# Two-layer trunk: SwiGLU FFNs around an SSM, attention and spatial-gating mixer

A Trainium2 kernel in Tile, and a series of changes to it. Each change is traced through the code, then its result is given.

The kernel runs two layers on 256 tokens, held as two 128-token tiles `h[t]`; each layer is a gated FFN, a mixer with SSM, attention and spatial-gating branches, and a second gated FFN. Weights stream as 128 x 1024 blocks through the `raw` ring, and ScalarE and VectorE split each into an F32R high part and a low part for three TensorE products per slice. Python generators hold the evacuation work: every `pump` in a matmul loop counts down their pauses and writes the next piece of each task that is due, and `finish` writes a task to its end where its result is needed. Activations share twelve `b4` and six `b2` SBUF slots, and PSUM is shared as five `acc` and three `tr` banks. Tile derives all semaphores from the reads and writes, so the written order of the pieces decides which slot can be released before which tile needs it.

## The inputs

The reference program's inputs, by name, type and shape:

~~~text
x: float32 [1, 256, 1024]
ffn1_pre_g: float32 [2, 1024]
ffn1_w_gu: float32 [2, 1024, 5632]
ffn1_w_down: float32 [2, 2816, 1024]
ffn1_post_g: float32 [2, 1024]
mix_pre_g: float32 [2, 1024]
w_in: float32 [2, 1024, 10768]
conv_w: float32 [2, 4, 1536]
conv_b: float32 [2, 1536]
dt_bias: float32 [2, 16]
a_log: float32 [2, 16]
d_skip: float32 [2, 16]
ssm_norm_g: float32 [2, 1024]
sgu_ln_g: float32 [2, 1024]
sgu_ln_b: float32 [2, 1024]
sgu_w: float32 [2, 8, 128, 128]
sgu_b: float32 [2, 8, 128]
p_attn: float32 [2, 1024, 1024]
p_ssm: float32 [2, 1024, 1024]
p_sgu: float32 [2, 1024, 1024]
w_out: float32 [2, 1024, 1024]
mix_post_g: float32 [2, 1024]
ffn2_pre_g: float32 [2, 1024]
ffn2_w_gu: float32 [2, 1024, 5632]
ffn2_w_down: float32 [2, 2816, 1024]
ffn2_post_g: float32 [2, 1024]
~~~

## The kernel

This version passes the check below.

~~~python
from contextlib import ExitStack
import numpy as np
import concourse.bass as bass
import concourse.tile as tile
from concourse import mybir
from concourse._compat import with_exitstack
F32 = mybir.dt.float32
BF16 = mybir.dt.bfloat16
F32R = mybir.dt.float32r
AF = mybir.ActivationFunctionType
ALU = mybir.AluOpType
AX = mybir.AxisListType
P = 128
L = 2
S = 256
NT = S // P
D = 1024
KD = D // P
FF = 2816
KF = FF // P
NH = 8
HD = 128
SH = 16
SP = 64
SG = 2
CT = 12
EPS = 1e-6
NEG = -1e30
C_GELU = 0.7978845608028654
A_GELU = 0.044715
FCH = [512] * 5 + [256]
C_ID, C_TRI, C_MASK, C_DIST, C_FOLD, C_SEL, C_N = 0, 128, 256, 384, 640, 656, 664
G_F1, G_MX, G_F2, G_SSM, G_CW, G_CB, G_N = 0, 8, 16, 24, 32, 80, 92
RAW, SPLIT, HOLD, START, NEAR, PACE = 6, 11, 6, 2, 1, 0
B4, B2 = 12, 6
ACC, TR = 5, 3
W = {'gw': 6.5, 'tr': 0, 'parts': 0, 'sq': 1.3, 'lead': 3.9, 'sq2': 5.2, 'hh': 5.2, 'x0': 0.65, 'cv': 5.2, 'cs': 6.5, 'xs': 0, 'dt1': 2.6, 'dt2': 0, 'dt3': 5.2, 'cb': 2.6, 'w1': 1.3, 'w2': 5.2, 'ys': 3.9, 'qk': 3.9, 'vv': 0, 'qs': 0, 'ex': 0, 'p1': 10.4, 'p2': 0, 'p3': 3.9, 'ge': 0, 'ln': 10.4, 'sv': 0, 'yc': 9.1, 'mg': 3.9}
@with_exitstack
def trunk(ctx, tc, a):
    nc = tc.nc
    V, A, G, T = nc.vector, nc.scalar, nc.gpsimd, nc.tensor
    cst = ctx.enter_context(tc.tile_pool(name="cst", bufs=1))
    ring = ctx.enter_context(tc.tile_pool(name="ring", bufs=1))
    big = ctx.enter_context(tc.tile_pool(name="big", bufs=1))
    sm = ctx.enter_context(tc.tile_pool(name="sm", bufs=2))
    psum = ctx.enter_context(tc.tile_pool(name="psum", bufs=1, space=bass.MemoryType.PSUM))
    ctx.enter_context(tc.manual_schedule())
    def b4(name, shape=(P, 1024), dt=F32):
        return big.tile(list(shape), dt, name=name, tag="b4", bufs=B4)
    def b2(name, shape=(P, 512), dt=F32):
        return big.tile(list(shape), dt, name=name, tag="b2", bufs=B2)
    def acc(name):
        return psum.tile([P, 512], F32, name=name, tag="acc", bufs=ACC)
    def accs(name):
        slots = {}
        def dst(key, t):
            if (key, t) not in slots:
                slots[key, t] = acc(name)
            return slots[key, t]
        return slots, dst
    def tr(name):
        return psum.tile([P, 512], F32, name=name, tag="tr", bufs=TR)
    def small(name, n, dt=F32, bufs=2):
        return sm.tile([P, n], dt, name=name, tag=name, bufs=bufs)
    con = cst.tile([P, C_N], F32, name="con")
    par = cst.tile([P, L, G_N], F32, name="par")
    h = [cst.tile([P, D], F32, name=f"h{t}") for t in range(NT)]
    ident, tri, mask = (con[:, o:o + P] for o in (C_ID, C_TRI, C_MASK))
    alibi = [con[:, C_DIST + P:C_FOLD], con[:, C_DIST:C_FOLD]]
    hpar = cst.tile([P, L, 3, SH], F32, name="hpar")
    ones = cst.tile([P, P], F32, name="ones")
    V.memset(ones, 1.0)
    nhalf = cst.tile([P, 1], F32, name="nhalf")
    G.memset(nhalf, -0.5)
    fold = con[:2 * SH, C_FOLD:C_FOLD + SH]
    sel = cst.tile([P, 8], F32R, name="sel")
    def row(name, l, width=D):
        t = b4(f"row_{name}{l}")
        src = a[name]
        nc.sync.dma_start(t[:, :width], bass.AP(tensor=src.tensor, offset=src.offset + l * width,
                                                  ap=[[0, P], [1, width]]))
        return t
    tasks = []
    def spawn(g, wait=0):
        e = [g, wait, False]
        tasks.append(e)
        return e
    def step(e):
        try:
            e[1] = next(e[0]) or 0
        except StopIteration:
            e[2] = True
            tasks.remove(e)
    def tick(us):
        for e in list(tasks):
            if e[2]:
                continue
            e[1] -= us
            if e[1] <= 0:
                step(e)
    def finish(*es):
        for e in es:
            while not e[2]:
                step(e)
    blocks = []
    for l in range(L):
        for n in range(44):
            blocks.append(a["gu1"][l, n])
        for n in range(KF):
            blocks.append(a["dn1"][l, n])
        for n in range(84 + 32):
            blocks.append(a["mix"][l, n])
        for n in range(44):
            blocks.append(a["gu2"][l, n])
        for n in range(KF):
            blocks.append(a["dn2"][l, n])
    NB = len(blocks)
    raws, parts = {}, {}
    todo = []
    def load(i):
        if i < NB:
            raws[i] = ring.tile([P, 1024], F32, name="raw", tag="raw", bufs=RAW)
            nc.sync.dma_start(raws[i], blocks[i])
    def open_first():
        hi, lo = (ring.tile([P, 1024], F32R, name=n, tag=n, bufs=SPLIT) for n in ("whi", "wlo"))
        w = raws.pop(0)
        for o in (0, 512):
            c = slice(o, o + 512)
            A.copy(hi[:, c], w[:, c])
            V.tensor_tensor(lo[:, c], w[:, c], hi[:, c].bitcast(F32), op=ALU.subtract)
            parts[0] = (hi, lo)
            yield 0
        load(RAW)
    def split(i):
        if i >= NB:
            return
        hi = ring.tile([P, 1024], F32R, name="whi", tag="whi", bufs=SPLIT)
        lo = ring.tile([P, 1024], F32R, name="wlo", tag="wlo", bufs=SPLIT)
        w = raws.pop(i)
        A.copy(hi, w)
        V.tensor_tensor(lo, w, hi.bitcast(F32), op=ALU.subtract)
        parts[i] = (hi, lo)
        load(i + RAW)
    def done(i):
        del parts[i]
        todo.append(i + SPLIT)
    def need(i):
        while i not in parts:
            split(todo.pop(0))
    lead = [0]
    chains = [0]
    clock, paced = [0.0], [-9.0]
    def pump(us):
        clock[0] += us
        tick(us)
        if todo and clock[0] - paced[0] >= PACE and (chains[0] == 0 or todo[0] - lead[0] <= NEAR):
            paced[0] = clock[0]
            split(todo.pop(0))
    pos = [0]
    def unit(i, t, items, xh, xl, dst):
        hi, lo = parts[i]
        for k, off, n, key, first, last in items:
            o = dst(key, t)[:, :n]
            T.matmul(o, xh(k, t), hi[:, off:off + n], start=first, stop=False)
            T.matmul(o, xh(k, t), lo[:, off:off + n], start=False, stop=False)
            T.matmul(o, xl(k, t), hi[:, off:off + n], start=False, stop=last)
    def gemm(items, xh, xl, dst, head=0, tail=0, on_done=None, ends=False):
        n = len(items)
        i0 = pos[0]
        pos[0] += n
        order = [(j, t, items[j]) for j in range(head, n - tail) for t in range(NT)]
        def by_tile(lo, hi, ends=False):
            keys = sorted({it[3] for j in range(lo, hi) for it in items[j]})
            out = []
            for t in range(NT):
                if t == 0 or ends:
                    out += [(j, t, [it for it in items[j] if it[3] == key]) for key in keys for j in range(lo, hi)]
                else:
                    out += [(j, t, items[j]) for j in range(lo, hi)]
            return [p for p in out if p[2]]
        order = by_tile(0, head) + order + by_tile(n - tail, n, ends)
        final = {j: n_ for n_, (j, _, _) in enumerate(order)}
        for n_, (j, t, part) in enumerate(order):
            need(i0 + j)
            lead[0] = max(lead[0], i0 + j)
            unit(i0 + j, t, part, xh, xl, dst)
            if final[j] == n_:
                done(i0 + j)
            if on_done is not None:
                for it in part:
                    if it[5]:
                        on_done(it[3], t)
            pump(len(part) * 0.65 * part[0][2] / 512)
    def gemm_w(n, x, name, out):
        i0 = pos[0]
        pos[0] += n
        for j in range(n):
            i = i0 + j
            need(i)
            lead[0] = max(lead[0], i)
            hi, lo = parts[i]
            o = acc(name)
            for k in range(KD):
                c = slice(k * P, (k + 1) * P)
                xk = x.all[:, k].rearrange("p a t -> p (a t)")
                first, last = k == 0, k == KD - 1
                pair = [(o, hi, xk, first, last), (o[:, :S], lo, xk[:, :S], False, False)]
                for dst, w, m, a, z in (pair[::-1] if last else pair):
                    T.matmul(dst, w[:, c], m, start=a, stop=z)
                if last:
                    done(i)
                    out[j] = o
                if k % 4 == 3:
                    pump(1.39)
    def chunk(key, kt=KD, n=512):
        per = 1024 // n
        return [[(b * per + j, j * n, n, key, b * per + j == 0, b * per + j == kt - 1) for j in range(per)]
                for b in range(kt // per)]
    def rsqrt(ss, name, scale, eps=EPS, coef=1.0):
        ss = list(ss)
        v = small(name + "v", 1)
        G.tensor_scalar(v, ss[0], scale / coef ** 2, eps / coef ** 2, op0=ALU.mult, op1=ALU.add)
        if len(ss) > 1:
            G.tensor_scalar(v, ss[1], scale / coef ** 2, v, op0=ALU.mult, op1=ALU.add)
        r = small(name, 1, bufs=4)
        G.tensor_tensor(r, v, nhalf, op=ALU.pow)
        return r
    def sumsq(src, name):
        ss = small(name, 1, bufs=4)
        junk = b2("junk", (P, src.shape[-1]), BF16)
        A.activation(junk, src, AF.Square, accum_out=ss)
        return ss
    def halves(ps, hi, lo):
        p3 = ps.rearrange("p (k t) -> p k t", k=4)
        A.copy(hi, p3)
        V.tensor_tensor(lo, p3, hi.bitcast(F32), op=ALU.subtract)
    def to_parts(src, hi, lo, gcol=None, scale=None, cut=((0, 4), (4, 8)), gap=W["parts"], made=None):
        for k0, k1 in cut:
            m = k1 - k0
            ps = tr("xtr")
            for k in range(k0, k1):
                T.transpose(ps[:, (k - k0) * P:(k - k0 + 1) * P], src[:, k * P:(k + 1) * P], ident)
            ps = ps[:, :m * P]
            if gcol is None:
                o_h, o_l = (x[:, k0:k1, :] for x in (hi, lo))
                p3 = ps.rearrange("p (k t) -> p k t", k=m)
                if scale is None:
                    A.copy(o_h, p3)
                    V.tensor_tensor(o_l, p3, o_h.bitcast(F32), op=ALU.subtract)
                else:
                    A.activation(o_h, p3, AF.Copy, scale=scale)
                    V.scalar_tensor_tensor(o_l, p3, scale, o_h.bitcast(F32), op0=ALU.mult, op1=ALU.subtract)
            else:
                o_h, o_l = (x[:, k0:k1, :] for x in (hi, lo))
                xg = b2("xg", (P, m, P))
                V.tensor_tensor(xg, ps.rearrange("p (k t) -> p k t", k=m),
                                gcol[:, k0:k1, None].to_broadcast([P, m, P]), op=ALU.mult)
                A.copy(o_h, xg)
                V.tensor_tensor(o_l, xg, o_h.bitcast(F32), op=ALU.subtract)
            if made is not None:
                made.update(range(k0, k1))
            yield gap
    class XT:
        def __init__(self, name):
            self.hi, self.lo = {}, {}
            self.name = name
        def new(self, t):
            self.hi[t] = b4(f"{self.name}h{t}", (P, KD, P), F32R)
            self.lo[t] = b4(f"{self.name}l{t}", (P, KD, P), F32R)
            return self.hi[t], self.lo[t]
        def h(self, k, t):
            return self.hi[t][:, k, :]
        def l(self, k, t):
            return self.lo[t][:, k, :]
    class XW:
        def __init__(self):
            self.all = None
        def new(self, t):
            if self.all is None:
                self.all = big.tile([P, KD, 2 * NT, P], F32R, name="xw", tag="xw", bufs=1)
            return self.all[:, :, t, :], self.all[:, :, NT + t, :]
        def h(self, k, t):
            return self.all[:, k, t, :]
        def l(self, k, t):
            return self.all[:, k, NT + t, :]
    def pre(t, x, r2, gcol, cut, made):
        yield from to_parts(h[t], *x.new(t), gcol=gcol, cut=cut, gap=2.0, made=made)
        yield W["sq"]
        r2[t] = rsqrt([sumsq(h[t], "s2")], "r2", 1.0 / D)
    class After:
        def __init__(self, slots, nxt, factor=1.0):
            self.factor = factor
            nxt = (nxt[0](), *nxt[1:])
            self.slots, self.nxt, self.ready, self.tasks = slots, nxt, set(), {}
        def __call__(self, key, t):
            self.ready.add((key, t))
            if t not in self.tasks:
                self.tasks[t] = spawn(self.run(t, *self.nxt))
        def run(self, t, grow, coef, x, r2, gcol, out):
            ss, pg = [], []
            for q in range(2):
                while (q, t) not in self.ready:
                    yield 0
                ss.append(sumsq(self.slots[q, t], "s1"))
                g = b2("pg")
                V.tensor_tensor(g, self.slots[q, t], grow[:, q * 512:q * 512 + 512], op=ALU.mult)
                pg.append(g)
                if q == 1:
                    chains[0] += 1
            r = rsqrt(ss, "r1", 1.0 / (D * self.factor ** 2), coef=coef / self.factor)
            ends = out is not None and t == NT - 1
            wide = 256 if ends else 512
            for n, o in enumerate(range(0, D, wide)):
                c, g = slice(o, o + wide), pg[o // 512][:, o % 512:o % 512 + wide]
                if ends and n == 0:
                    A.activation(g, g, AF.Copy, scale=r)
                    G.tensor_tensor(h[t][:, c], g, h[t][:, c], op=ALU.add)
                else:
                    V.scalar_tensor_tensor(h[t][:, c], g, r, h[t][:, c], op0=ALU.mult, op1=ALU.add)
                if out is not None and not ends:
                    nc.sync.dma_start(out[t * P:(t + 1) * P, c], h[t][:, c])
            if ends:
                for q, o in ((nc.sync, 256), (nc.scalar, 512), (nc.sync, 768), (nc.scalar, 0)):
                    q.dma_start(out[t * P:(t + 1) * P, o:o + 256], h[t][:, o:o + 256])
            if out is None:
                yield W["lead"]
                yield from to_parts(h[t], *x.new(t), gcol=gcol)
            chains[0] -= 1
            if out is None:
                yield W["sq2"]
                r2[t] = rsqrt([sumsq(h[t], "s2")], "r2", 1.0 / D)
    def ffn(x, r2, nxt, head=HOLD):
        hT = {}
        es = {}
        def evac(c, t, g, u, w):
            s = b2("silu")
            A.activation(s[:, :w], g[:, :w], AF.Silu, scale=r2[t])
            while u() is None:
                yield 0
            hh = b2("hh")
            V.scalar_tensor_tensor(hh[:, :w], u()[:, :w], r2[t], s[:, :w], op0=ALU.mult, op1=ALU.mult)
            yield W["hh"]
            n = w // P
            pt = tr("htr")
            for j in range(n):
                T.transpose(pt[:, j * P:(j + 1) * P], hh[:, j * P:(j + 1) * P], ident)
            if c not in hT:
                new = b4 if n > 2 else b2
                hT[c] = (new("hTh", (P, NT, n, P), F32R), new("hTl", (P, NT, n, P), F32R))
            hi, lo = (z[:, t] for z in hT[c])
            p3 = pt[:, :w].rearrange("p (k t) -> p k t", k=n)
            A.copy(hi, p3)
            V.tensor_tensor(lo, p3, hi.bitcast(F32), op=ALU.subtract)
        def gated(c, w):
            slots, dst = accs("gu")
            full = {}
            def on_done(key, t):
                if key == 0:
                    es[c, t] = spawn(evac(c, t, slots[0, t], lambda: full.get(t), w))
                else:
                    full[t] = slots[1, t]
            gemm(chunk(0, n=w) + chunk(1, n=w), x.h, x.l, dst, head=head if c == 0 else 0, on_done=on_done)
        for c, w in enumerate(FCH):
            gated(c, w)
        items = [[(k, 512 * j, 512, j, k == 0, k == KF - 1) for j in range(2)] for k in range(KF)]
        def hx(i):
            def get(k, t):
                finish(es[k // 4, t])
                return hT[k // 4][i][:, t, k % 4, :]
            return get
        slots, dst = accs("dn")
        after = After(slots, nxt)
        gemm(items, hx(0), hx(1), dst, tail=HOLD, on_done=after, ends=nxt[-1] is not None)
        return after.tasks
    def dt_weights(l):
        raw = small("dtraw", KD * SH, bufs=1)
        nc.sync.dma_start(raw, a["wdt"][l])
        yield 26.0
        w = small("dtw", KD * 2 * SH, F32R, 1).rearrange("p (k n) -> p k n", k=KD)
        r3 = raw.rearrange("p (k n) -> p k n", k=KD)
        V.tensor_copy(w[:, :, :SH], r3)
        V.tensor_tensor(w[:, :, SH:], r3, w[:, :, :SH].bitcast(F32), op=ALU.subtract)
        wdt[l] = w
    wdt = {}
    def spatial_weights(l):
        ws = b4("wsp", (P, 8, P))
        nc.sync.dma_start(ws, a["sgw"][l].rearrange("g j i -> j g i"))
        sb = b4("sgub", (P, 8, P))
        src = a["sgu_b"]
        nc.sync.dma_start(sb.rearrange("p g i -> p (g i)"),
                          bass.AP(tensor=src.tensor, offset=src.offset + l * D, ap=[[0, P], [1, D]]))
        gb = row("sgu_ln_g", l), row("sgu_ln_b", l), sb
        yield W["gw"]
        V.tensor_tensor(ws, ws, tri[:, None, :].to_broadcast([P, 8, P]), op=ALU.mult)
        wsp[l] = ws, *gb
    wsp = {}
    def mixer(l, x, r2, nxt):
        pl = par[:, l, :]
        def project(name, head=0, nch=1):
            slots, dst = accs(name)
            items = []
            for c in range(nch):
                items += chunk(c)
            gemm(items, x.h, x.l, dst, head=head)
            return [[slots[c, t] for t in range(NT)] for c in range(nch)]
        halfr = {}
        rb = {}
        def factors():
            for t in range(NT):
                halfr[t] = small("halfr", 1, bufs=4)
                G.tensor_scalar(halfr[t], r2[t], 0.5, 0.0, op0=ALU.mult, op1=ALU.add)
        def factor_rows():
            ps = tr("rb")
            for t in range(NT):
                dg = b2("diag", (P, P))
                V.tensor_scalar(dg, ident, r2[t], None, op0=ALU.mult)
                T.matmul(ps[:, t * P:(t + 1) * P], ones, dg, start=True, stop=True)
            rb[0] = small("rb", S, bufs=1)
            A.copy(rb[0], ps[:, :S])
            yield 0
        def joined(o, parts, f=1.0):
            for j in range(4):
                while j not in parts:
                    yield 0
                ps = parts.pop(j)
                A.copy(o[:, j, :], ps[:, S:])
                V.tensor_tensor(o[:, j, :], ps[:, :S], o[:, j, :], op=ALU.add)
            finish(rows[0])
            V.scalar_tensor_tensor(o, o, f, rb[0][:, None, :].to_broadcast([P, 4, S]), op0=ALU.mult, op1=ALU.mult)
        def columns(name, task, *args):
            parts = {}
            e = spawn(task(*args, parts))
            gemm_w(4, x.x, name, parts)
            return e
        xs = {}
        bc = {}
        st = {}
        def conv(c, parts):
            xc = b4("xc", (P, 4, S))
            yield from joined(xc, parts)
            o = b4("conv", (P, 4, S))
            w = lambda j, k: pl[:, G_CW + 4 * (4 * c + j) + k:G_CW + 4 * (4 * c + j) + k + 1]
            for j in range(4):
                ct = 4 * c + j
                A.activation(o[:, j, :], xc[:, j, :], AF.Identity, scale=w(j, 3),
                             bias=pl[:, G_CB + ct:G_CB + ct + 1])
            for jj in (0, 2):
                for k in range(3):
                    s = 3 - k
                    for j in (jj, jj + 1):
                        V.scalar_tensor_tensor(o[:, j, s:], xc[:, j, :S - s], w(j, k), o[:, j, s:],
                                               op0=ALU.mult, op1=ALU.add)
                yield W["cv"]
            A.activation(o, o, AF.Silu)
            yield W["cs"]
            if c < 2:
                for t in range(NT):
                    if t not in xs:
                        xs[t] = b4(f"xs{t}")
                    pt = tr("xstr")
                    for j in range(4):
                        T.transpose(pt[:, j * P:(j + 1) * P], o[:, j, t * P:(t + 1) * P], ident)
                    A.copy(xs[t][:, 512 * c:512 * c + 512], pt)
                    yield W["xs"]
            else:
                bc["T"] = o
                pt = tr("btr")
                for g in range(SG):
                    T.transpose(pt[:, g * P:(g + 1) * P], o[:, g, 0:P], ident)
                bc["b"] = b2("btok", (P, SG * P))
                A.copy(bc["b"], pt[:, :SG * P])
        def dt_task(wdt):
            pw = tr("dtps")
            for t in range(NT):
                o = pw[:2 * SH, t * P:(t + 1) * P]
                for k in range(KD):
                    T.matmul(o, wdt[:, k, :], x.h(k, t), start=k == 0, stop=False)
                    T.matmul(o, wdt[:, k, :], x.l(k, t), start=False, stop=k == KD - 1)
            dw = b2("dtT", (2 * SH, S))
            A.copy(dw, pw[:2 * SH, :S])
            yield W["dt1"]
            if l == 0:
                V.tensor_copy(sel, con[:, C_SEL:C_SEL + 8])
            n = NT * SH
            ps = tr("dtps")
            for t in range(NT):
                T.matmul(ps[:, t * SH:(t + 1) * SH], dw[:, t * P:(t + 1) * P], fold, start=True, stop=True)
            v = small("dtv", n, bufs=1)
            for t in range(NT):
                V.scalar_tensor_tensor(v[:, t * SH:(t + 1) * SH], ps[:, t * SH:(t + 1) * SH], r2[t],
                                       hpar[:, l, 0, :], op0=ALU.mult, op1=ALU.add)
            av = small("dtav", n, bufs=1)
            V.scalar_tensor_tensor(av, v, -1.0, v, op0=ALU.mult, op1=ALU.max)
            e = small("dte", n, bufs=1)
            A.activation(e, av, AF.Exp, scale=-1.0)
            den = small("dtden", n, bufs=1)
            V.tensor_scalar(den, e, 2.0, None, op0=ALU.add)
            V.reciprocal(den, den)
            z = small("dtz", n, bufs=1)
            V.tensor_tensor(z, e, den, op=ALU.mult)
            z2 = small("dtz2", n, bufs=1)
            V.tensor_tensor(z2, z, z, op=ALU.mult)
            p = small("dtp", n, bufs=1)
            V.tensor_scalar(p, z2, 1.0 / 17, None, op0=ALU.mult)
            yield W["dt2"]
            for m in (15, 13, 11, 9, 7, 5, 3):
                V.scalar_tensor_tensor(p, p, 1.0 / m, z2, op0=ALU.add, op1=ALU.mult)
            V.scalar_tensor_tensor(p, p, 1.0, z, op0=ALU.add, op1=ALU.mult)
            V.tensor_scalar(v, v, 0.0, None, op0=ALU.max)
            dt = small("dt", n, bufs=1)
            V.scalar_tensor_tensor(dt, p, 2.0, v, op0=ALU.mult, op1=ALU.add)
            ea = small("ea", SH, bufs=1)
            A.activation(ea, hpar[:, l, 1, :], AF.Exp)
            dta = small("dta", n, bufs=1)
            d3 = lambda q: q.rearrange("p (t h) -> p t h", t=NT)
            V.scalar_tensor_tensor(d3(dta), d3(dt), -1.0, ea[:, None, :].to_broadcast([P, NT, SH]),
                                   op0=ALU.mult, op1=ALU.mult)
            dtg = small("dtg", 4 * 40, bufs=1)
            G.memset(dtg, 0.0)
            d4 = dtg.rearrange("p (j r) -> p j r", j=4)
            for o in (0, 32):
                V.tensor_copy(d4[:, :, o:o + 8], dta.rearrange("p (g j) -> p j g", j=4))
            yield W["dt3"]
            pr = tr("acsT")
            for j in range(4):
                T.matmul(pr[:40, j * P:(j + 1) * P], d4[:, j, :], tri, start=True, stop=True)
            sums = b2("acsr", (P, 512), F32R)
            G.memset(sums.bitcast(F32), 0.0)
            A.copy(sums[:40, :], pr[:40, :])
            V.tensor_tensor(sums[32:40, :], pr[32:40, :], sums[32:40, :].bitcast(F32), op=ALU.subtract)
            pa = tr("acs")
            T.matmul(pa[:, 0:n], tri, dta, start=True, stop=True)
            T.matmul(pa[:, n:n + SH], ones, dta[:, 0:SH], start=True, stop=True)
            nacs = small("nacs", n, bufs=1)
            V.tensor_scalar(nacs, pa[:, 0:n], -1.0, None, op0=ALU.mult)
            eac = small("eac", SH, bufs=1)
            A.activation(eac, pa[:, SH:n], AF.Exp)
            dec = small("dec", SH, bufs=1)
            V.tensor_tensor(dec, pa[:, n:n + SH], nacs[:, 0:SH], op=ALU.add)
            A.activation(dec, dec, AF.Exp)
            V.tensor_tensor(dec, dec, dt[:, 0:SH], op=ALU.mult)
            st.update(dt=dt, sums=sums, nacs=nacs, eac=eac, dec=dec)
        zs = {}
        def z_evac(c, ps):
            for t in range(NT):
                if t not in zs:
                    zs[t] = b4(f"zs{t}")
                A.activation(zs[t][:, 512 * c:512 * c + 512], ps[t], AF.Silu,
                             scale=r2[t])
            yield 0
        h3 = lambda q, n=SH: q.rearrange("p (h e) -> p h e", h=n)
        def ssd(ysx, rs):
            bT = lambda g, t: bc["T"][:, g, t * P:(t + 1) * P]
            cT = lambda g, t: bc["T"][:, 2 + g, t * P:(t + 1) * P]
            pc = tr("cb")
            for t in range(NT):
                for g in range(SG):
                    T.matmul(pc[:, (2 * t + g) * P:(2 * t + g + 1) * P], bT(g, t), cT(g, t), start=True, stop=True)
            cb = b2("cbt")
            A.copy(cb, pc)
            xw = b4("xw")
            V.tensor_tensor(h3(xw), h3(xs[0]), st["dec"][:, :, None].to_broadcast([P, SH, SP]), op=ALU.mult)
            yield W["cb"]
            xdt, y = {}, {}
            def scaled(t):
                y[t] = b4(f"y{t}")
                V.tensor_tensor(h3(y[t]), h3(xs[t]), hpar[:, l, 2, :, None].to_broadcast([P, SH, SP]),
                                op=ALU.mult)
                xdt[t] = xs[t]
                V.tensor_tensor(h3(xdt[t]), h3(xs[t]),
                                st["dt"][:, t * SH:(t + 1) * SH, None].to_broadcast([P, SH, SP]), op=ALU.mult)
            ws = {}
            def weights(t, q):
                pb = tr("seg")
                g = t * 4 + q
                T.matmul(pb, sel[:, g:g + 1].to_broadcast([P, P]), st["sums"], start=True, stop=True)
                w = b2("ssw", (P, 4, P))
                V.tensor_tensor(w, pb.rearrange("p (h i) -> p h i", h=4),
                                mask[:, None, :].to_broadcast([P, 4, P]), op=ALU.add)
                for j in range(4):
                    c = t * SH + q * 4 + j
                    A.activation(w[:, j, :], w[:, j, :], AF.Exp, bias=st["nacs"][:, c:c + 1])
                cc = 2 * t + q // 2
                V.tensor_tensor(w, w, cb[:, None, cc * P:(cc + 1) * P].to_broadcast([P, 4, P]), op=ALU.mult)
                ws[t, q] = w
            state = b4("state")
            for t in range(NT):
                for g in range(SG):
                    weights(t, 2 * g)
                    if g == 0:
                        scaled(t)
                    yield W["w1"]
                    weights(t, 2 * g + 1)
                    if t == 0:
                        pst = tr("state")
                        T.matmul(pst, bc["b"][:, g * P:(g + 1) * P], xw[:, 512 * g:512 * g + 512],
                                 start=True, stop=True)
                        A.copy(state[:, 512 * g:512 * g + 512], pst)
                    yield W["w2"]
                    c = slice(512 * g, 512 * g + 512)
                    py = tr("yd")
                    for q in (2 * g, 2 * g + 1):
                        for j in range(4):
                            hh = q * 4 + j
                            T.matmul(py[:, (hh - 8 * g) * SP:(hh - 8 * g + 1) * SP], ws[t, q][:, j, :],
                                     xdt[t][:, hh * SP:(hh + 1) * SP], start=True, stop=True)
                        ws.pop((t, q))
                    V.tensor_tensor(y[t][:, c], py, y[t][:, c], op=ALU.add)
                    if t == 1:
                        po = tr("yo")
                        T.matmul(po, cT(g, 1), state[:, c], start=True, stop=True)
                        tmp = b2("yo")
                        V.tensor_tensor(h3(tmp, 8), h3(po, 8),
                                        st["eac"][:, 8 * g:8 * g + 8, None].to_broadcast([P, 8, SP]), op=ALU.mult)
                        V.tensor_tensor(y[t][:, c], y[t][:, c], tmp, op=ALU.add)
                    V.tensor_tensor(y[t][:, c], y[t][:, c], zs[t][:, c], op=ALU.mult)
                rs[t] = rsqrt([sumsq(y[t], "sy")], "rs", 1.0 / D)
                yield W["ys"]
                yield from to_parts(y[t], *ysx.new(t), gcol=pl[:, G_SSM:G_SSM + 8])
        qk = {}
        def qk_evac(which, c, parts):
            qk[which, c] = b4(f"{which}T", (P, 4, S))
            yield from joined(qk[which, c], parts, float(HD) ** -0.5 if which == "q" else 1.0)
        vv = {}
        def v_evac(c, ps):
            for t in range(NT):
                if t not in vv:
                    vv[t] = b4(f"v{t}")
                A.activation(vv[t][:, 512 * c:512 * c + 512], ps[t], AF.Copy, scale=r2[t])
            yield W["vv"]
        def attention(yax, free):
            for t in range(NT):
                while t and not free:
                    yield 0
                n = (t + 1) * P
                per = 512 // n
                sc = {}
                mx = small("mx", NH)
                for g in range(2):
                    sc[g] = (b4 if t else b2)("sc", (P, 4, n))
                    for u in range(0, 4, per):
                        ps = tr("qk")
                        for j in range(per):
                            hh = u + j
                            T.matmul(ps[:, j * n:(j + 1) * n], qk["q", g][:, hh, t * P:(t + 1) * P],
                                     qk["k", g][:, hh, 0:n], start=True, stop=True)
                        for j in range(per):
                            hh = u + j
                            V.scalar_tensor_tensor(sc[g][:, hh, :], alibi[t], 2.0 ** -(4 * g + hh + 1),
                                                   ps[:, j * n:(j + 1) * n], op0=ALU.mult, op1=ALU.add)
                        yield W["qs"]
                    V.reduce_max(mx[:, 4 * g:4 * g + 4], sc[g], axis=AX.X)
                nmx = small("nmx", NH)
                V.tensor_scalar(nmx, mx, -1.0, None, op0=ALU.mult)
                den = small("den", NH)
                for g in range(2):
                    for j in range(4):
                        c = slice(4 * g + j, 4 * g + j + 1)
                        A.activation(sc[g][:, j, :], sc[g][:, j, :], AF.Exp, bias=nmx[:, c], accum_out=den[:, c])
                    yield W["ex"]
                rden = small("rden", NH)
                V.reciprocal(rden, den)
                for g in range(2):
                    V.tensor_tensor(sc[g], sc[g], rden[:, 4 * g:4 * g + 4, None].to_broadcast([P, 4, n]), op=ALU.mult)
                hi, lo = yax.new(t)
                for g in range(2):
                    yield W["p1"]
                    pts = {}
                    for k in range(t + 1):
                        pt = tr("ptr")
                        for j in range(4):
                            T.transpose(pt[:, j * P:(j + 1) * P], sc[g][:, j, k * P:(k + 1) * P], ident)
                        pts[k] = b2("pT", (P, 4, P))
                        A.copy(pts[k], pt.rearrange("p (h q) -> p h q", h=4))
                        yield W["p2"]
                    yield W["p3"]
                    po = tr("pv")
                    for j in range(4):
                        hh = 4 * g + j
                        for k in range(t + 1):
                            T.matmul(po[:, j * P:(j + 1) * P], vv[k][:, hh * HD:(hh + 1) * HD], pts[k][:, j, :],
                                     start=k == 0, stop=k == t)
                    halves(po, hi[:, 4 * g:4 * g + 4, :], lo[:, 4 * g:4 * g + 4, :])
        uu, vg = {}, {}
        def gelu_evac(store, name, c, ps):
            for t in range(NT):
                if t not in store:
                    store[t] = b4(f"{name}{t}")
                p1 = ps[t]
                xx = b2("gx")
                A.activation(xx, p1, AF.Copy, scale=r2[t])
                x2 = b2("gx2")
                A.activation(x2, p1, AF.Square, scale=r2[t])
                V.scalar_tensor_tensor(x2, x2, 1.0 / A_GELU, xx, op0=ALU.add, op1=ALU.mult)
                A.activation(x2, x2, AF.Tanh, scale=C_GELU * A_GELU)
                V.scalar_tensor_tensor(store[t][:, 512 * c:512 * c + 512], x2, 1.0, xx, op0=ALU.add, op1=ALU.mult)
                yield W["ge"]
        def gelu_columns(store, c, parts):
            o = store[c] = b4("u", (P, 4, S))
            yield from joined(o, parts)
            x2 = b4("gu2", (P, 4, S))
            A.activation(x2, o, AF.Square)
            V.scalar_tensor_tensor(x2, x2, 1.0 / A_GELU, o, op0=ALU.add, op1=ALU.mult)
            A.activation(x2, x2, AF.Tanh, scale=C_GELU * A_GELU)
            yield W["ge"]
            V.scalar_tensor_tensor(o, x2, 1.0, o, op0=ALU.add, op1=ALU.mult)
        def spatial_norm():
            ws, lng, lnb, sb = wsp[l]
            for t in range(NT):
                bs = small("bs", 12)
                for q in range(2):
                    V.bn_stats(bs[:, 6 * q:6 * q + 6], vg[t][:, 512 * q:512 * q + 512])
                mv = small("mv", 2)
                V.bn_aggr(mv, bs)
                rv = rsqrt([mv[:, 1:2]], "rv", 1.0, eps=4 * EPS)
                V.scalar_tensor_tensor(vg[t], vg[t], mv[:, 0:1], lng, op0=ALU.subtract, op1=ALU.mult)
                V.scalar_tensor_tensor(vg[t], vg[t], rv, lnb, op0=ALU.mult, op1=ALU.add)
                yield W["ln"]
        def sgu(ycx):
            ws, sb = wsp[l][0], wsp[l][3]
            for t in range(NT):
                hi, lo = ycx.new(t)
                for q in range(2):
                    ps = tr("sv")
                    for j in range(4):
                        g = 4 * q + j
                        T.matmul(ps[:, j * P:(j + 1) * P], vg[t][:, g * P:(g + 1) * P], ws[:, g, :],
                                 start=True, stop=True)
                    g4 = slice(4 * q, 4 * q + 4)
                    v = b2("svb", (P, 4, P))
                    V.tensor_tensor(v, ps.rearrange("p (g i) -> p g i", g=4), sb[:, g4, :], op=ALU.add)
                    V.scalar_tensor_tensor(v, v, 0.5, uu[q][:, :, t * P:(t + 1) * P], op0=ALU.mult, op1=ALU.mult)
                    A.copy(hi[:, g4, :], v)
                    V.tensor_tensor(lo[:, g4, :], v, hi[:, g4, :].bitcast(F32), op=ALU.subtract)
                    yield W["sv"]
                yield W["yc"]
        merged = {}
        def gate_evac(store, c, ps, rs):
            for t in range(NT):
                g = b2("gate")
                A.activation(g, ps[t], AF.Tanh, scale=halfr[t])
                if rs is not None:
                    V.tensor_scalar(g, g, 1.0, None, op0=ALU.add)
                store[c, t] = g
            yield 0
        def merge(t, slots, ready, store, rs, then=None):
            if rs is not None:
                merged[t] = b4(f"merged{t}")
            for c in range(2):
                while (c, t) not in ready:
                    yield 0
                o = merged[t][:, 512 * c:512 * c + 512]
                p1, g = slots[c, t], store[c, t]
                if rs is not None:
                    V.scalar_tensor_tensor(o, p1, rs[t], g, op0=ALU.mult, op1=ALU.mult)
                else:
                    V.scalar_tensor_tensor(g, g, 1.0, p1, op0=ALU.add, op1=ALU.mult)
                    V.tensor_tensor(o, o, g, op=ALU.add)
            yield 0
            if then is not None:
                yield W["mg"]
                yield from to_parts(merged[t], *then.new(t))
        def branch(bx, rs, need, then=None):
            store = {}
            es = []
            for c in range(2):
                [ps] = project("gate")
                es.append(spawn(gate_evac(store, c, ps, rs)))
            finish(*need)
            finish(*es)
            slots, dst = accs("br")
            ready, out = set(), {}
            def on_done(key, t):
                ready.add((key, t))
                if t not in out:
                    out[t] = spawn(merge(t, slots, ready, store, rs, then))
            gemm(chunk(0) + chunk(1), bx.h, bx.l, dst, tail=8 if then is not None else 0, on_done=on_done)
            return out
        ysx, yax, ycx, mx = XT("ys"), XT("ya"), XT("yc"), XT("mg")
        rs = {}
        ze = [spawn(z_evac(c, ps)) for c, ps in enumerate(project("z", head=HOLD, nch=2))]
        factors()
        rows = [spawn(factor_rows(), wait=5.2)]
        dte = spawn(dt_task(wdt[l]))
        cv = [columns("xbc", conv, c) for c in range(3)]
        finish(*ze)
        at = [columns("q", qk_evac, "q", c) for c in range(2)]
        finish(*cv, dte)
        ss = spawn(ssd(ysx, rs))
        for c in range(2):
            at.append(columns("k", qk_evac, "k", c))
        for c in range(2):
            at.append(spawn(v_evac(c, project("v")[0])))
        finish(*at)
        free = []
        att = spawn(attention(yax, free))
        b0 = branch(ysx, rs, [ss])
        free.append(True)
        gl = []
        for c in range(2):
            gl.append(spawn(gelu_evac(vg, "vg", c, project("vg")[0])))
        b1 = branch(yax, None, [att, *b0.values()])
        gw = spawn(spatial_weights(l))
        finish(*gl)
        gl = [columns("u", gelu_columns, uu, 0)]
        finish(gw)
        sn = spawn(spatial_norm())
        gl.append(columns("u", gelu_columns, uu, 1))
        finish(*gl, sn)
        sg = spawn(sgu(ycx), wait=5.2)
        b2_ = branch(ycx, None, [sg, *b1.values()], then=mx)
        ready = set()
        def mh(k, t):
            if t not in ready:
                finish(b2_[t])
                ready.add(t)
            return mx.h(k, t)
        slots, dst = accs("wo")
        after = After(slots, nxt, factor=2.0)
        gemm(chunk(0) + chunk(1), mh, mx.l, dst, head=8, on_done=after)
        return after.tasks
    g1 = par[:, 0, G_F1:G_F1 + 8]
    nc.sync.dma_start(h[0][:, :256], a["x"][:P, :256])
    nc.scalar.dma_start(ident, a["con"][:, C_ID:C_ID + P])
    raws[0] = ring.tile([P, 1024], F32, name="raw", tag="raw", bufs=RAW)
    nc.sync.dma_start(raws[0][:, :512], blocks[0][:, :512])
    nc.scalar.dma_start(g1, a["par"][:, 0, G_F1:G_F1 + 8])
    nc.sync.dma_start(h[0][:, 256:512], a["x"][:P, 256:512])
    nc.sync.dma_start(raws[0][:, 512:], blocks[0][:, 512:])
    load(1)
    nc.sync.dma_start(h[1][:, :512], a["x"][P:, :512])
    nc.sync.dma_start(h[0][:, 512:], a["x"][:P, 512:])
    load(2)
    nc.sync.dma_start(h[1][:, 512:], a["x"][P:, 512:])
    for i in range(3, RAW):
        load(i)
    nc.sync.dma_start(par[:, 0, 8:], a["par"][:, 0, 8:])
    nc.sync.dma_start(par[:, 1, :], a["par"][:, 1, :])
    nc.sync.dma_start(con[:, P:], a["con"][:, P:])
    nc.sync.dma_start(hpar, bass.AP(tensor=a["hpar"].tensor, offset=a["hpar"].offset,
                                    ap=[[0, P], [1, L * 3 * SH]]))
    idle = tr("warm")
    def warm(n):
        for _ in range(n):
            T.matmul(idle[:, :64], ones, ones[:, :64], start=True, stop=True)
    warm(5)
    x, r2 = XW(), {}
    cuts = [((0, 2), (2, 4), (4, 8)), ((0, 4), (4, 8))]
    made = [set(), set()]
    first = [spawn(pre(t, x, r2, g1, cuts[t], made[t]), wait=t) for t in range(NT)]
    opening = spawn(open_first())
    step(first[0])
    step(opening)
    warm(2)
    step(first[0])
    finish(opening)
    split(1)
    todo.extend(range(2, SPLIT))
    def opened(k, t):
        while k not in made[t]:
            step(first[t])
    x = guarded(x, opened)
    for l in range(L):
        def stage(name, coef, gpre, l=l):
            nx, nr = XW(), {}
            return nx, nr, (lambda: row(name, l), coef, nx, nr, gpre, a["out"] if gpre is None else None)
        nx, nr, nxt = stage("ffn1_post_g", 0.5, par[:, l, G_MX:G_MX + 8])
        dtw = spawn(dt_weights(l))
        tail = ffn(x, r2, nxt, head=HOLD if l else START)
        finish(dtw)
        x, r2 = guarded(nx, gate_on(tail, finish)), nr
        nx, nr, nxt = stage("mix_post_g", 1.0, par[:, l, G_F2:G_F2 + 8])
        tail = mixer(l, x, r2, nxt)
        x, r2 = guarded(nx, gate_on(tail, finish)), nr
        last = l == L - 1
        nx, nr, nxt = stage("ffn2_post_g", 0.5, None if last else par[:, l + 1, G_F1:G_F1 + 8])
        tail = ffn(x, r2, nxt)
        if last:
            finish(*tail.values())
        else:
            x, r2 = guarded(nx, gate_on(tail, finish)), nr
def gate_on(tail, finish):
    seen = set()
    def wait(k, t):
        if t not in seen:
            finish(tail[t])
            seen.add(t)
    return wait
class guarded:
    def __init__(self, x, wait):
        self.x, self.wait = x, wait
    def h(self, k, t):
        self.wait(k, t)
        return self.x.h(k, t)
    def l(self, k, t):
        return self.x.l(k, t)
def _chunks(w, n=512):
    lay, k, cols = w.shape
    per = 1024 // n
    v = w.reshape(lay, k // (per * P), per, P, cols // n, n).transpose(0, 4, 1, 3, 2, 5)
    return v.reshape(lay, cols // n, k // (per * P), P, 1024)
def _gated(w):
    parts = []
    c0 = 0
    for n in FCH:
        for half in (0, FF):
            parts.append(_chunks(w[:, :, half + c0:half + c0 + n], n)[:, 0])
        c0 += n
    return np.ascontiguousarray(np.concatenate(parts, axis=1))
def _constants():
    i = np.arange(P)
    con = np.zeros((P, C_N), np.float32)
    con[:, C_ID:C_ID + P] = np.eye(P)
    con[:, C_TRI:C_TRI + P] = i[:, None] <= i[None, :]
    con[:, C_MASK:C_MASK + P] = np.where(i[:, None] <= i[None, :], 0.0, NEG)
    q, k = P + i[:, None], np.arange(S)[None, :]
    con[:, C_DIST:C_FOLD] = np.where(k <= q, k - q, NEG)
    con[:2 * SH, C_FOLD:C_FOLD + SH] = np.tile(np.eye(SH), (2, 1))
    con[:8, C_SEL:C_SEL + 8] = con[32:40, C_SEL:C_SEL + 8] = np.eye(8)
    return con
def _arrays(i):
    f = {k: np.ascontiguousarray(v, dtype=np.float32) for k, v in i.items()}
    w = f["w_in"]
    cut = np.cumsum([0, 1024, 1024, 1024, 1024, 1536, 16, 1024, 1024, 1024, 1024, 1024])
    q, k, v, z, xbc, dt, u, vg, g0, g1, g2 = (w[:, :, s:e] for s, e in zip(cut[:-1], cut[1:]))
    order = [z, (xbc,), (q,), (k,), v, g1, f["p_ssm"], vg, g0, f["p_attn"], (u,), g2, f["p_sgu"], f["w_out"]]
    mix = [(_chunks(m[0], P) if isinstance(m, tuple) else _chunks(m)).reshape(L, -1, P, 1024) for m in order]
    col = lambda m: m.reshape(L, -1, P).transpose(0, 2, 1)
    par = np.concatenate(
        [col(f["ffn1_pre_g"]), col(f["mix_pre_g"]), col(f["ffn2_pre_g"]), col(f["ssm_norm_g"]),
         f["conv_w"].reshape(L, 4, CT, P).transpose(0, 3, 2, 1).reshape(L, P, 48),
         col(f["conv_b"])], axis=2)
    return {
        "x": f["x"].reshape(S, D),
        "con": _constants(),
        "par": par.transpose(1, 0, 2),
        "hpar": np.stack([f["dt_bias"], f["a_log"], f["d_skip"]], axis=1),
        "gu1": _gated(f["ffn1_w_gu"]),
        "dn1": f["ffn1_w_down"].reshape(L, KF, P, D),
        "gu2": _gated(f["ffn2_w_gu"]),
        "dn2": f["ffn2_w_down"].reshape(L, KF, P, D),
        "mix": np.concatenate(mix, axis=1),
        "wdt": dt.reshape(L, KD, P, SH).transpose(0, 2, 1, 3).reshape(L, P, KD * SH),
        "sgw": f["sgu_w"].transpose(0, 1, 3, 2),
        "ffn1_post_g": f["ffn1_post_g"],
        "mix_post_g": f["mix_post_g"],
        "ffn2_post_g": f["ffn2_post_g"],
        "sgu_b": f["sgu_b"].reshape(L, D),
        "sgu_ln_g": f["sgu_ln_g"],
        "sgu_ln_b": f["sgu_ln_b"],
    }
def kernel(**inputs):
    import concourse.bacc as _bacc
    from concourse.bass_utils import run_bass_kernel_spmd as _run
    nc = _bacc.Bacc("TRN2", target_bir_lowering=False, num_devices=1)
    arrays, a = {}, {}
    for name, v in _arrays(inputs).items():
        v = np.ascontiguousarray(v)
        arrays[f"in_{name}"] = v
        a[name] = nc.dram_tensor(f"in_{name}", v.shape, mybir.dt.from_np(v.dtype), kind="ExternalInput").ap()
    a["out"] = nc.dram_tensor("out_0", (S, D), F32, kind="ExternalOutput").ap()
    with tile.TileContext(nc) as tc:
        trunk(tc, a)
    r = _run(nc, [arrays], core_ids=[0])
    return r.results[0]["out_0"].reshape(1, S, D)
~~~

## The check

Each version is built for the chip and then run in the instruction-level simulator with its race detector on. The run must end, and the outputs must be finite and agree with the reference within bounds. A version can fail by a data race (a PSUM bank conflict among them), a semaphore race, a deadlock, NaN or inf, wrong values, a read of memory that it has not written, or a refusal by the build. The simulator fills memory that was never written with NaN and refuses most reads of bytes that still belong to an earlier tile. Tile gives a tile its slot at its first write; tiles of one tag take their slots in the order in which the code first writes them, while other ready work may be reordered; a deadlock over slots is found when the kernel is built.

## Change 1, to the kernel above

~~~diff
--- before.py
+++ after.py
@@ -793,7 +793,7 @@
             at.append(spawn(v_evac(c, project("v")[0])))
         finish(*at)
         free = []
-        att = spawn(attention(yax, free))
+        att = spawn(attention(yax, free), wait=6.5)
         b0 = branch(ysx, rs, [ss])
         free.append(True)
         gl = []
@@ -903,8 +903,10 @@
     parts = []
     c0 = 0
     for n in FCH:
-        for half in (0, FF):
-            parts.append(_chunks(w[:, :, half + c0:half + c0 + n], n)[:, 0])
+        halves = [w[:, :, half + c0:half + c0 + n] for half in (0, FF)]
+        if 2 * n == 512:
+            halves = [np.concatenate(halves, axis=2)]
+        parts += [_chunks(m)[:, 0] for m in halves]
         c0 += n
     return np.ascontiguousarray(np.concatenate(parts, axis=1))
 def _constants():
~~~

The change spawns `attention` with `wait=6.5` and makes `_gated` concatenate the gate and up columns of the 256-wide chunk into 512-wide blocks. Two things are to be checked: whether the `b2` and `b4` slots that the later `attention` takes are released by instructions written earlier, and whether the blocks that `_gated` packs hold the columns that `gated` reads through `chunk(0, n=w) + chunk(1, n=w)`.

Each `project("gate")` pumps eight times by 1.3, so a wait of 6.5 starts `attention` inside the first of them. `ssd` has by then written its last `py` matmuls, during the second `project("v")`, so every `ssw` and `cbt` reader is written. At t=0 two `sc` and four `gate` tiles fill the six `b2` slots, and `pT` follows the transposes that last read `sc[0]`. In `b4`, six `qT`, `kT` and `v` tiles, four `ysx` tiles and two `yax` tiles make twelve. `merged[0]` and `merged[1]` follow and take `ysx` slots, which the matmuls of the branch's last block release; the weight parts of those matmuls are split before `merged[0]` is written, and nothing on TensorE ahead of them waits for it. At t=1 the last `qT` and `kT` reads are written before `vg0`. The slots hold.

For n=256 the test `2 * n == 512` is true, and `_chunks(m)` runs with its default 512. Block 0 then holds, in steps of 256 columns, gate k=0, up k=0, gate k=1, up k=1. `gated` still uses `chunk(0, n=w)` with per = 4 and takes those four pieces as gate k=0 to 3. Block 1, really k=2 and 3, is multiplied by slices 4 to 7, and blocks 2 and 3 feed the up sum with gate columns among them. Hidden columns 2560 to 2815 are finite but wrong in all four FFNs.

Verdict: it gives wrong values.

Result: the version gave wrong values.

~~~text
output 0 (1, 256, 1024): relative error 3.892e-01 (under 2e-2 is asked for); farthest at (0, 74, 862): 2.775010347366333 for -1.0034654140472412
~~~

## Change 2, to the kernel above

~~~diff
--- before.py
+++ after.py
@@ -410,11 +410,14 @@
                 halfr[t] = small("halfr", 1, bufs=4)
                 G.tensor_scalar(halfr[t], r2[t], 0.5, 0.0, op0=ALU.mult, op1=ALU.add)
         def factor_rows():
+            dg = []
+            for t in range(NT):
+                dg.append(b2("diag", (P, P)))
+                V.tensor_scalar(dg[t], ident, r2[t], None, op0=ALU.mult)
+            yield 3.9
             ps = tr("rb")
             for t in range(NT):
-                dg = b2("diag", (P, P))
-                V.tensor_scalar(dg, ident, r2[t], None, op0=ALU.mult)
-                T.matmul(ps[:, t * P:(t + 1) * P], ones, dg, start=True, stop=True)
+                T.matmul(ps[:, t * P:(t + 1) * P], ones, dg[t], start=True, stop=True)
             rb[0] = small("rb", S, bufs=1)
             A.copy(rb[0], ps[:, :S])
             yield 0
~~~

The change makes `factor_rows` write both `diag` tiles first, yield 3.9, and only then take its `rb` PSUM tile and issue the two matmuls. Two things are to be checked: whether the two `diag` tiles held over the yield leave enough `b2` slots for the tasks that run meanwhile, and whether `rb[0]` is written before every read of it in `joined`.

`rows` is spawned with `wait=5.2`, and `columns("xbc", conv, 0)` pumps eight times by 1.39. `factor_rows` therefore writes both `diag` tiles in pump 4 and its matmuls in pump 7. By then `z_evac` has written its `b4` tiles, and in that window `conv` writes only a `b4` tile. `dt_task` writes `dtT` in pump 1 and that tile's last readers, the `fold` matmuls, in pump 3; its next `b2` tile, `acsr`, comes after `W["dt3"]`, in pump 8. The earlier `pg` and `junk` tiles belong to `After` tasks that `gate_on` finished inside the `z` projection, before its first matmul on each token tile. Two of six slots are held, and `ps = tr("rb")` takes its bank only at the first matmul, after the pause.

`joined` first collects parts 0 to 3, and `gemm_w` stores part 3 just before pump 8. It then calls `finish(rows[0])`, which steps the generator until it ends. `A.copy(rb[0], ps[:, :S])` is thus written before `V.scalar_tensor_tensor` reads `rb[0]`, whatever the yields are, and Tile turns that written order into a semaphore wait.

Verdict: it passes the check.

Result: the version passed the check.

## Change 3, on top of change 2

~~~diff
--- before.py
+++ after.py
@@ -332,40 +332,47 @@
     def ffn(x, r2, nxt, head=HOLD):
         hT = {}
         es = {}
-        def evac(c, t, g, u, w):
-            s = b2("silu")
-            A.activation(s[:, :w], g[:, :w], AF.Silu, scale=r2[t])
-            while u() is None:
-                yield 0
-            hh = b2("hh")
-            V.scalar_tensor_tensor(hh[:, :w], u()[:, :w], r2[t], s[:, :w], op0=ALU.mult, op1=ALU.mult)
+        def evac(c, w, gate, up):
+            silu, hh = {}, {}
+            for t in range(NT):
+                while gate(t) is None:
+                    yield 0
+                silu[t] = b2("silu")
+                A.activation(silu[t][:, :w], gate(t), AF.Silu, scale=r2[t])
+            for t in range(NT):
+                while up(t) is None:
+                    yield 0
+                hh[t] = b2("hh")
+                V.scalar_tensor_tensor(hh[t][:, :w], up(t), r2[t], silu[t][:, :w], op0=ALU.mult, op1=ALU.mult)
             yield W["hh"]
             n = w // P
-            pt = tr("htr")
-            for j in range(n):
-                T.transpose(pt[:, j * P:(j + 1) * P], hh[:, j * P:(j + 1) * P], ident)
-            if c not in hT:
-                new = b4 if n > 2 else b2
-                hT[c] = (new("hTh", (P, NT, n, P), F32R), new("hTl", (P, NT, n, P), F32R))
-            hi, lo = (z[:, t] for z in hT[c])
-            p3 = pt[:, :w].rearrange("p (k t) -> p k t", k=n)
-            A.copy(hi, p3)
-            V.tensor_tensor(lo, p3, hi.bitcast(F32), op=ALU.subtract)
+            pt = {}
+            for t in range(NT):
+                pt[t] = tr("htr")
+                for j in range(n):
+                    T.transpose(pt[t][:, j * P:(j + 1) * P], hh[t][:, j * P:(j + 1) * P], ident)
+            new = b4 if n > 2 else b2
+            hT[c] = (new("hTh", (P, NT, n, P), F32R), new("hTl", (P, NT, n, P), F32R))
+            for t in range(NT):
+                hi, lo = (z[:, t] for z in hT[c])
+                p3 = pt[t][:, :w].rearrange("p (k t) -> p k t", k=n)
+                A.copy(hi, p3)
+                V.tensor_tensor(lo, p3, hi.bitcast(F32), op=ALU.subtract)
         def gated(c, w):
             slots, dst = accs("gu")
-            full = {}
-            def on_done(key, t):
-                if key == 0:
-                    es[c, t] = spawn(evac(c, t, slots[0, t], lambda: full.get(t), w))
-                else:
-                    full[t] = slots[1, t]
-            gemm(chunk(0, n=w) + chunk(1, n=w), x.h, x.l, dst, head=head if c == 0 else 0, on_done=on_done)
+            full = set()
+            def part(key, o):
+                return lambda t: slots[key, t][:, o:o + w] if (key, t) in full else None
+            halves_ = 2 if w == 512 else 1
+            items = [b for key in range(halves_) for b in chunk(key)]
+            es[c] = spawn(evac(c, w, part(0, 0), part(1, 0) if halves_ == 2 else part(0, w)))
+            gemm(items, x.h, x.l, dst, head=head if c == 0 else 0, on_done=lambda key, t: full.add((key, t)))
         for c, w in enumerate(FCH):
             gated(c, w)
         items = [[(k, 512 * j, 512, j, k == 0, k == KF - 1) for j in range(2)] for k in range(KF)]
         def hx(i):
             def get(k, t):
-                finish(es[k // 4, t])
+                finish(es[k // 4])
                 return hT[k // 4][i][:, t, k % 4, :]
             return get
         slots, dst = accs("dn")
@@ -560,7 +567,8 @@
                 for g in range(SG):
                     T.matmul(pc[:, (2 * t + g) * P:(2 * t + g + 1) * P], bT(g, t), cT(g, t), start=True, stop=True)
             cb = b2("cbt")
-            A.copy(cb, pc)
+            V.tensor_tensor(cb.rearrange("p (c i) -> p c i", c=4), pc.rearrange("p (c i) -> p c i", c=4),
+                            tri[:, None, :].to_broadcast([P, 4, P]), op=ALU.mult)
             xw = b4("xw")
             V.tensor_tensor(h3(xw), h3(xs[0]), st["dec"][:, :, None].to_broadcast([P, SH, SP]), op=ALU.mult)
             yield W["cb"]
@@ -578,11 +586,11 @@
                 g = t * 4 + q
                 T.matmul(pb, sel[:, g:g + 1].to_broadcast([P, P]), st["sums"], start=True, stop=True)
                 w = b2("ssw", (P, 4, P))
-                V.tensor_tensor(w, pb.rearrange("p (h i) -> p h i", h=4),
-                                mask[:, None, :].to_broadcast([P, 4, P]), op=ALU.add)
                 for j in range(4):
                     c = t * SH + q * 4 + j
-                    A.activation(w[:, j, :], w[:, j, :], AF.Exp, bias=st["nacs"][:, c:c + 1])
+                    V.tensor_scalar(w[:, j, :], pb[:, j * P:(j + 1) * P], st["nacs"][:, c:c + 1], 0.0,
+                                    op0=ALU.add, op1=ALU.min)
+                A.activation(w, w, AF.Exp)
                 cc = 2 * t + q // 2
                 V.tensor_tensor(w, w, cb[:, None, cc * P:(cc + 1) * P].to_broadcast([P, 4, P]), op=ALU.mult)
                 ws[t, q] = w
@@ -593,12 +601,12 @@
                     if g == 0:
                         scaled(t)
                     yield W["w1"]
-                    weights(t, 2 * g + 1)
                     if t == 0:
                         pst = tr("state")
                         T.matmul(pst, bc["b"][:, g * P:(g + 1) * P], xw[:, 512 * g:512 * g + 512],
                                  start=True, stop=True)
                         A.copy(state[:, 512 * g:512 * g + 512], pst)
+                    weights(t, 2 * g + 1)
                     yield W["w2"]
                     c = slice(512 * g, 512 * g + 512)
                     py = tr("yd")
@@ -783,7 +791,7 @@
         rs = {}
         ze = [spawn(z_evac(c, ps)) for c, ps in enumerate(project("z", head=HOLD, nch=2))]
         factors()
-        rows = [spawn(factor_rows(), wait=5.2)]
+        rows = [spawn(factor_rows(), wait=1.3)]
         dte = spawn(dt_task(wdt[l]))
         cv = [columns("xbc", conv, c) for c in range(3)]
         finish(*ze)
@@ -906,8 +914,10 @@
     parts = []
     c0 = 0
     for n in FCH:
-        for half in (0, FF):
-            parts.append(_chunks(w[:, :, half + c0:half + c0 + n], n)[:, 0])
+        halves = [w[:, :, half + c0:half + c0 + n] for half in (0, FF)]
+        if 2 * n == 512:
+            halves = [np.concatenate(halves, axis=2)]
+        parts += [_chunks(m)[:, 0] for m in halves]
         c0 += n
     return np.ascontiguousarray(np.concatenate(parts, axis=1))
 def _constants():
~~~

The change evacuates both token tiles of an FFN chunk in one `evac` task, merges the 256-wide gate and up blocks, moves the SSD mask into `cb`, and retimes `factor_rows`. Two things are to be checked: whether `evac` reads each `gu` tile before a later chunk needs its `acc` slot, and whether clamping `w` at zero and masking `cb` with `tri` preserves the causal weights.

In `gemm`, the unit that closes a group calls `on_done`, which adds `(key, t)` to `full`, and then `pump`, whose `tick` steps `evac` because it yielded 0. A 512-wide chunk has four `gu` tiles. `silu[0]`, `silu[1]`, `hh[0]` and `hh[1]` each read one, the last in the pump of the chunk's final unit, before the next chunk's first matmul is written. With `ACC` at 5, no `acc` tile waits for a reader that is written after it. The 256-wide chunk uses two tiles: `part(0, 0)` takes columns 0 to 255 and `part(0, w)` columns 256 to 511, as the joined blocks now lie.

`pc` has keys on partitions and queries on columns, because `bT` is stationary. `pb` plus `nacs` is the cumulative sum at the query minus that at the key. `dta` is never positive, so for key <= query the difference is at most 0, rounding apart, and `min` does not change it beyond that. For key > query the clamp gives exp(0) = 1, and `tri` has made `cb` zero there, so the product is 0. All four blocks of `cb` are masked.

Verdict: it passes the check.

Result: the version passed the check.

## Change 4, on top of change 3

~~~diff
--- before.py
+++ after.py
@@ -34,7 +34,7 @@
 RAW, SPLIT, HOLD, START, NEAR, PACE = 6, 11, 6, 2, 1, 0
 B4, B2 = 12, 6
 ACC, TR = 5, 3
-W = {'gw': 6.5, 'tr': 0, 'parts': 0, 'sq': 1.3, 'lead': 3.9, 'sq2': 5.2, 'hh': 5.2, 'x0': 0.65, 'cv': 5.2, 'cs': 6.5, 'xs': 0, 'dt1': 2.6, 'dt2': 0, 'dt3': 5.2, 'cb': 2.6, 'w1': 1.3, 'w2': 5.2, 'ys': 3.9, 'qk': 3.9, 'vv': 0, 'qs': 0, 'ex': 0, 'p1': 10.4, 'p2': 0, 'p3': 3.9, 'ge': 0, 'ln': 10.4, 'sv': 0, 'yc': 9.1, 'mg': 3.9}
+W = {'gw': 6.5, 'tr': 0, 'parts': 0, 'sq': 1.3, 'lead': 3.9, 'sq2': 5.2, 'hh': 5.2, 'x0': 0.65, 'cv': 5.2, 'cs': 6.5, 'xs': 0, 'dt1': 2.6, 'dt2': 0, 'dt3': 5.2, 'cb': 2.6, 'w1': 2.6, 'w2': 6.5, 'ys': 3.9, 'qk': 3.9, 'vv': 0, 'qs': 0, 'ex': 0, 'p1': 10.4, 'p2': 0, 'p3': 3.9, 'ge': 0, 'ln': 10.4, 'sv': 0, 'yc': 9.1, 'mg': 3.9}
 @with_exitstack
 def trunk(ctx, tc, a):
     nc = tc.nc
~~~

The change raises the pauses `W["w1"]` and `W["w2"]` in `ssd` to 2.6 and 6.5. Two things are to be checked: whether the `b4` slots held by `xs`, `zs`, `y` and `state` are released by instructions written before the later `b4` tiles that reuse them, and whether the `ssw` and `cbt` tiles held over the longer pauses fit the six `b2` slots beside other tasks' tiles.

After `spawn(ssd(ysx, rs))` the `k` columns pump sixteen times by 1.39 and the first `project("v")` eight times by 1.3, so the first `v_evac` steps in pump 25. `ssd` steps in pumps 1, 3, 5, 10, 12, 17, 20, 21, 22 and 24, where it writes `weights(1, 1)` and pauses 6.5. In pump 25 `b4` holds two `qT`, two `kT`, `bc["T"]`, `state`, `xs1`, `zs1`, `y1`, two `ysx` tiles and `v0`: twelve. `v1` is the thirteenth.

Releases start only with t=1, g=1, whose `py` matmuls need `Exp` results written after `v1`'s activation. The Trainium skill's TensorE page calls ScalarE's queue strict FIFO. The `Exp` stands behind the activation, the activation waits for a slot, and the slot waits for the `Exp`. The next `A.copy(hi, w)` is stuck there too: six `raw` slots stay full, VectorE stops at the `lo` subtraction, and `seg`, `yd` and `yo` keep the three `tr` banks.

`b2` is not short: over the pauses at most `cbt`, `acsr`, `btok` and two `ssw` tiles still have readers to be written, five of six, and a later `ssw` takes the slot of one whose `py` matmuls are already written.

Verdict: it deadlocks.

Result: the version deadlocked.

~~~text
DeadlockException: Deadlock detected!
Tile v1_2952 (needed by I-2953, InstActivation from kernel.py::640) is waiting for a slot of tag 'b4' of pool 'big' (bufs=12); all of that tag's slots are held by conv_2295, kT_2558, kT_2685, qT_2321, qT_2442, state_2584, v0_2950, xs1_2259, y1_2907, ysh0_2860, ysl0_2861, zs1_1841.
Tile raw_2965 (needed by I-2966, InstDMACopy from kernel.py::123) is waiting for a slot of tag 'raw' (without tag= or offset=, a tile's tag is its name) of pool 'ring' (bufs=6); all of that tag's slots are held by raw_2782, raw_2808, raw_2846, raw_2875, raw_2914, raw_2941.
Tile seg_3040 (needed by I-3041, InstMatmult from kernel.py::587) is waiting for a slot of tag 'tr' of pool 'psum' (bufs=3); all of that tag's slots are held by seg_3013, yd_2997, yo_3007.
[cut]
~~~

## Change 5, on top of change 3

~~~diff
--- before.py
+++ after.py
@@ -417,14 +417,11 @@
                 halfr[t] = small("halfr", 1, bufs=4)
                 G.tensor_scalar(halfr[t], r2[t], 0.5, 0.0, op0=ALU.mult, op1=ALU.add)
         def factor_rows():
-            dg = []
-            for t in range(NT):
-                dg.append(b2("diag", (P, P)))
-                V.tensor_scalar(dg[t], ident, r2[t], None, op0=ALU.mult)
-            yield 3.9
             ps = tr("rb")
             for t in range(NT):
-                T.matmul(ps[:, t * P:(t + 1) * P], ones, dg[t], start=True, stop=True)
+                dg = b2("diag", (P, P))
+                V.tensor_scalar(dg, ident, r2[t], None, op0=ALU.mult)
+                T.matmul(ps[:, t * P:(t + 1) * P], ones, dg, start=True, stop=True)
             rb[0] = small("rb", S, bufs=1)
             A.copy(rb[0], ps[:, :S])
             yield 0
@@ -804,7 +801,7 @@
             at.append(spawn(v_evac(c, project("v")[0])))
         finish(*at)
         free = []
-        att = spawn(attention(yax, free))
+        att = spawn(attention(yax, free), wait=6.5)
         b0 = branch(ysx, rs, [ss])
         free.append(True)
         gl = []
~~~

The change lets `factor_rows` build each `diag` tile directly before its matmul, without the 3.9 yield, and spawns `attention` with `wait=6.5`. Two things are to be checked: whether the delayed `sc` and `pT` tiles fit the `b2` slots beside the `gate` and `ssw` tiles without a circular wait, and whether `factor_rows` completes `rb[0]` before `joined` multiplies by it.

`ssd` writes its last `py` matmuls inside the second `project("v")`, which ends before `attention` is spawned, so no `ssw` or `cbt` tile then lacks a written reader. The wait of 6.5 ends within the eight 1.3 pumps of the first `project("gate")`. At t=0 `attention` takes two `sc` tiles, and the two `gate_evac` tasks take four `gate` tiles: six of six `b2`. `pT` is the seventh. It is written after `W["p1"]`, behind the four transposes that are the only remaining readers of `sc[0]`, so it waits on TensorE work written before it. The `gate` tiles go to `merge`, which nothing in `pT` holds back; `merged[0]`, a thirteenth `b4` tile, waits for the matmuls of the branch's last block to release `ysx`, and their weight parts are split before it. No circle exists.

`factor_rows` is spawned with `wait=1.3`, and the first pump of `columns("xbc", conv, 0)` is 1.39. That one step writes both `diag` tiles, both matmuls and `A.copy(rb[0], ps[:, :S])`. `joined` needs part 3, stored just before pump 8, and calls `finish(rows[0])` ahead of its multiply. `rb[0]` is written before each read.

Verdict: it passes the check.

Result: the version passed the check.

## Change 6, on top of change 3

~~~diff
--- before.py
+++ after.py
@@ -586,11 +586,11 @@
                 g = t * 4 + q
                 T.matmul(pb, sel[:, g:g + 1].to_broadcast([P, P]), st["sums"], start=True, stop=True)
                 w = b2("ssw", (P, 4, P))
+                V.tensor_tensor(w, pb.rearrange("p (h i) -> p h i", h=4),
+                                mask[:, None, :].to_broadcast([P, 4, P]), op=ALU.add)
                 for j in range(4):
                     c = t * SH + q * 4 + j
-                    V.tensor_scalar(w[:, j, :], pb[:, j * P:(j + 1) * P], st["nacs"][:, c:c + 1], 0.0,
-                                    op0=ALU.add, op1=ALU.min)
-                A.activation(w, w, AF.Exp)
+                    A.activation(w[:, j, :], w[:, j, :], AF.Exp, bias=st["nacs"][:, c:c + 1])
                 cc = 2 * t + q // 2
                 V.tensor_tensor(w, w, cb[:, None, cc * P:(cc + 1) * P].to_broadcast([P, 4, P]), op=ALU.mult)
                 ws[t, q] = w
@@ -804,7 +804,7 @@
             at.append(spawn(v_evac(c, project("v")[0])))
         finish(*at)
         free = []
-        att = spawn(attention(yax, free))
+        att = spawn(attention(yax, free), wait=6.5)
         b0 = branch(ysx, rs, [ss])
         free.append(True)
         gl = []
~~~

The change returns `weights` to adding `mask` and taking four biased `Exp` activations, keeps the `tri` product in `cb`, and spawns `attention` with `wait=6.5`. Two things are to be checked: whether `mask` together with the `tri`-masked `cb` gives finite and correct causal weights, and whether the delayed `attention` gets its `b2` slots from tiles whose last reads are written earlier.

`mask` is 0 where partition <= column and -1e30 elsewhere, and `tri` is 1 and 0 at the same places. In `pb` the columns are queries and `nacs` belongs to the key on the partition, so an allowed entry is exp of a difference that is at most 0, since `dta` is never positive. It is multiplied by `cb` times 1. A forbidden entry is exp(-1e30) = 0 times a `cb` that is already 0. Both factors are finite, and masking twice gives the same weights as masking once.

`attention` waits 6.5, which ends inside the eight 1.3 pumps of the first gate projection. The last `ssw` and `cbt` readers, the t=1, g=1 multiplies and `py` matmuls of `ssd`, were written before the spawn, the last of them during the second `project("v")`. Two `sc` and four `gate` tiles then occupy six `b2` slots. The first `pT` copy is written after the transposes of `sc[0]`, whose slot they release; the second group's `pT` follows the transposes of `sc[1]` likewise. Every `b2` slot that `attention` takes comes from reads written earlier.

Verdict: it passes the check.

Result: the version passed the check.

## Change 7, on top of change 3

~~~diff
--- before.py
+++ after.py
@@ -914,10 +914,8 @@
     parts = []
     c0 = 0
     for n in FCH:
-        halves = [w[:, :, half + c0:half + c0 + n] for half in (0, FF)]
-        if 2 * n == 512:
-            halves = [np.concatenate(halves, axis=2)]
-        parts += [_chunks(m)[:, 0] for m in halves]
+        for half in (0, FF):
+            parts.append(_chunks(w[:, :, half + c0:half + c0 + n], n)[:, 0])
         c0 += n
     return np.ascontiguousarray(np.concatenate(parts, axis=1))
 def _constants():
~~~

The change makes `_gated` pack the gate and up halves of every chunk, the 256-wide one included, as separate blocks of width `n`. Two things are to be checked: whether the 256-wide blocks hold gate and up columns where `chunk(key)` and `part(0, w)` take them, and whether `_gated` still yields the 44 blocks per layer that `blocks` and `pos` count.

For n=256 `_chunks` has per = 1024 // 256 = 4, so the chunk's four blocks are gate k=0 to 3, gate k=4 to 7, up k=0 to 3 and up k=4 to 7, each slice 256 columns wide. `gated` has `halves_` = 1 for w = 256 and runs `chunk(0)` with n=512: block b gives k = 2b and 2b + 1 at columns 0 and 512. From block 0, slice k=0 therefore multiplies gate k=0 beside gate k=1, and `part(0, w)` later reads columns 256 to 511 of that sum as up. Slice k=1 meets gate k=2 and 3, and blocks 2 and 3 put up columns into the gate half. Hidden columns 2560 to 2815 are built from mismatched weights.

The five 512-wide chunks give 4 + 4 blocks each and the last gives 2 + 2, which is 44; `gemm` advances `pos` by 5 x 8 + 4 = 44. All later blocks line up and no read leaves its tile, so nothing is refused. In all four FFNs these 256 hidden columns are finite and wrong, and `dn` spreads them over every output column.

Verdict: it gives wrong values.

Result: the version gave wrong values.

~~~text
output 0 (1, 256, 1024): relative error 3.891e-01 (under 2e-2 is asked for); farthest at (0, 63, 724): 4.45990514755249 for 0.22468355298042297
~~~
